# A change to a kernel

A Trainium2 kernel in raw Bass. Each change is traced through the code before it is run; then its result is given, and at the end why.

## The inputs

From the reference program:

~~~python
D_MODEL = 1024
BATCH = 1
SEQ = 512
DEPTH = 2
HG_HEADS = 4
HG_DK = 128
HG_DV = 128
HG_WIDTH = HG_HEADS * HG_DK
HG_CHUNK = 64
AT_HEADS = 8
AT_KV_HEADS = 2
AT_HEAD_DIM = 64
AT_WIDTH = AT_HEADS * AT_HEAD_DIM
AT_KV_WIDTH = AT_KV_HEADS * AT_HEAD_DIM
WINDOW = 128
ATT_BLOCK = 128
N_BRANCH = 2
D_FF = 2816
N_NORMS = 6
EPS = 1e-6
IN_SIZES = (HG_WIDTH, HG_WIDTH, HG_WIDTH, HG_WIDTH,
            AT_WIDTH, AT_KV_WIDTH, AT_KV_WIDTH, D_MODEL, D_MODEL)
D_IN = sum(IN_SIZES)
IN_SPLITS = tuple(int(v) for v in np.cumsum(IN_SIZES)[:-1])
D_BRANCH = 512
D_MIX = 3 * D_BRANCH
A_HEADS = 4
A_QK_DIM = 64
A_V_DIM = 2 * A_QK_DIM
A_QK_COLS = A_HEADS * 2 * A_QK_DIM
A_V_COLS = A_HEADS * A_V_DIM
B_HEADS = 4
B_QK_DIM = 64
B_V_DIM = 128
B_QK_COLS = B_HEADS * B_QK_DIM
B_V_COLS = B_HEADS * B_V_DIM
RET_CHUNK = 128
ROPE_BASE = 10000.0
C_GROUPS = 4
C_GROUP_DIM = D_BRANCH // C_GROUPS
POOL_WINDOWS = (2, 4, 8, 16)
NUM_BUCKETS = 32
MAX_DISTANCE = 128
Q_BLOCK = 128
def setup_inputs(seed=0):
    out = dict(first_inputs(seed))
    for name, value in second_inputs(seed + 1).items():
        if name != "x":
            out[name + "_2"] = value
    return out
def setup_inputs(seed=0):
    import zlib
    import numpy as np
    out = dict(_drawn_inputs(seed))
    spreads = {}
    factors = {'attn_sinks': 2.673, 'diff_subln_w_2': 5.914, 'pool_scale_2': 2.741, 'rel_bias_2': 5.241}
    for name, (base, spread) in spreads.items():
        noise = np.random.default_rng([zlib.crc32(name.encode()), seed]).standard_normal(out[name].shape)
        drawn = base * np.exp(spread * noise) if base else spread * noise
        out[name] = __import__('jax').numpy.asarray(drawn.astype(out[name].dtype))
    for name, factor in factors.items():
        out[name] = (out[name] * factor).astype(out[name].dtype)
    return out
~~~

## The kernel

This version passes the check below. Parts that the changes do not touch are left out, as marked.

~~~python
from contextlib import ExitStack, contextmanager
import numpy as np
import concourse.bass as bass
from concourse import mybir
F32 = mybir.dt.float32
F16 = mybir.dt.float16
I8 = mybir.dt.int8
ALU = mybir.AluOpType
ACT = mybir.ActivationFunctionType
AX = mybir.AxisListType
P = 128
T = 512
# ... lines 13 to 20 left out
LEVELS = (64, 32, 16, 8, 4, 2, 1)
# ... lines 22 to 26 left out
SLOT = 2048
# ... lines 28 to 30 left out
A_HEADS = B_HEADS = 4
# ... lines 32 to 34 left out
MIX_ORDER = [("hf", 0), ("hq", 0), ("hf", 1), ("hi", 0), ("hq", 1), ("aq", 0), ("hg", 0), ("aq", 1), ("hi", 1), ("aq", 2), ("hg", 1), ("aq", 3),
             ("gate", 0), ("ak", 0), ("gate", 1), ("av", 0)] + [("gate", n) for n in range(2, 8)]
MIX_COL = dict(hq=0, hf=512, hi=1024, hg=1536, aq=2048, ak=2560, av=2688, gate=2816)
# ... lines 38 to 44 left out
AHEAD = 4
ATTN_SLOT = (21, 23)
MIX2_ORDER = [("aq", 0), ("ak", 0), ("av", 0), ("aq", 1), ("ak", 1), ("ag", 0), ("av", 1), ("ag", 1), ("cu", 0), ("cu", 1),
              ("bq", 0), ("bk", 0), ("bv", 0), ("bg", 0), ("bv", 1), ("bg", 1), ("cg", 0), ("cg", 1)]
MIX2_COL = dict(aq=0, ak=512, av=1024, ag=1536, bq=2048, bk=2304, bv=2560, bg=3072, cu=3584, cg=4096)
MIX2_UNITS = len(MIX2_ORDER)
MIX2_SLOTS = consecutive((0, 0, 0, 1) + (2,) * 14)
RET_SLOT, POOL_SLOT = 19, 28
# ... lines 53 to 58 left out
FFN_SLOTS, MIX_ALL = 22 + 12, 22 + 4 + 4
U_FFN, U_MIX = FFN_SLOTS - 1, MIX_ALL - 1
ACT_KINDS = ("hf", "hq", "hg", "gate", "ag", "bg", "cg")
def evacuated(n, by_act, order=MIX_ORDER):
    return sum((kind in ACT_KINDS) == by_act for kind, _ in order[:n])
MIX_ACT, MIX_DVE = evacuated(MIX_UNITS, True), evacuated(MIX_UNITS, False)
# ... lines 65 to 71 stand in the diff
PER2 = dict(split=24, land0=32 * 12, land1=32 * 12, hi_split=24, unit_done=23, evac=MIX2_DVE, evac_a=MIX2_ACT, pre_act=2, act_done=2, y_park=4, y_done=4,
            dec_pre=4, dec_done=4, sc_done=16, mx_ready=16, ex_done=16, p_ready=16, pt_done=16,
            pt_ready=16, o_rc=8, o_done=8, o_sq=8, o_ss=8, o_rt=8, o_rb=8, o_cp=8, m_ready=12, rot_ready=2, rot_land=64, ret_done=16, ret_ready=16, pw_land=16,
            pool_sum=1, pool_in=4, pool_done=4, pool_free=1, x_ready=4, rx=4, xn_ready=4, tp_done=8, hh_ready=8, h_ready=8)
SET_UP = dict(pre_act=PER1["pre_act"] + 1, act_done=PER1["act_done"] + 1)
LAST2 = dict(hi_split=21, land0=32 * 10, land1=32 * 11, gp_land=16)
class Tally:
    def __init__(self, **start):
        self.base, self.n, self.l, self.per, self.j, self.jper = dict(start), {}, 0, {}, 0, {}
    def next(self, name, by=1):
        self.n[name] = self.n.get(name, 0) + by
        return self.now(name)
    def now(self, name):
        v = self.base.get(name, 0) + self.n.get(name, 0)
        if self.per.get(name):
            v = self.l * self.per[name] + v
        if self.jper.get(name):
            v = self.j * self.jper[name] + v
        return v
    def at(self, name, count):
        return self.now(name) - self.n.get(name, 0) + count
    @contextmanager
    def layers(self, reg, per, count=DEPTH):
        for k, v in self.n.items():
            self.base[k] = self.base.get(k, 0) + v
        self.n, self.l, self.per = {}, reg, per
# ... lines 98 to 102 left out
        self.n, self.l, self.per = {}, 0, {}
# ... lines 104 to 112 left out
def attn_steps(q):
    found = []
    for kv in range(2):
        n, step = divmod(q - ATTN_SLOT[kv], 3)
        if 0 <= n < NB:
            found.append((step, 2 * n + kv))
    return sorted(found)
def build_program(nc, a, out):
    with ExitStack() as ctx:
        def sb(name, shape, dt=F32):
            return ctx.enter_context(nc.sbuf_tensor(name, shape, dt))
        def sem(name):
            return ctx.enter_context(nc.semaphore(name))
        x = sb("x", [P, NB, D])
        h_hi, h_lo = sb("h_hi", [P, KD, T], F16), sb("h_lo", [P, KD, T], F16)
        stage = sb("stage", [P, 2, SLOT])
# ... lines 129 to 135 left out
        r_post = sb("r_post", [P, T])
# ... lines 137 to 160 left out
        def spare(first):
            v = arena[:, first:first + SLOT].bitcast(F16)
            return v[:, 0:SLOT], v[:, SLOT:]
        first_w = spare(24000), spare(44 * 256)
        sc = f32(53, 8, HT)
        sums = f32(61, 8, HD)
        form = [f32(kb, 4, HT) for kb in (69, 53, 73, 57)]
        tf_hi_t, tf_lo_t = f16(77, 16, HT), f16(85, 16, HT)
# ... lines 169 to 174 stand in the diff
        ohg_hi = [arena[:, 512 * c:512 * c + 256].bitcast(F16) for c in range(4)]
        ohg_lo = [arena[:, 512 * c + 256:512 * c + 512].bitcast(F16) for c in range(4)]
        oat_hi, oat_lo = f16(8, 4, T), f16(12, 4, T)
        mx_hi, mx_lo = f16(16, KD, T), f16(24, KD, T)
        daq, dak, dV, dgs = f32(0, 4, T), f32(8, 4, T), f32(16, NB, T), f32(24, 4, T)
# ... lines 180 to 192 left out
        pu = [ctx.enter_context(nc.psum_tensor(f"pu{i}", [P, T], F32)) for i in range(4)]
        pm = [ctx.enter_context(nc.psum_tensor(f"pm{i}", [P, T], F32)) for i in range(4)]
# ... lines 195 to 202 left out
        land = [sem("land0"), sem("land1")]
# ... lines 204 to 206 left out
        evac = sem("evac")
# ... lines 208 to 211 left out
        x_ready = sem("x_ready")
        y0_sq = sem("y0_sq")
        y_park = sem("y_park")
        y_done = sem("y_done")
        y_sq = sem("y_sq")
        rt = sem("rt")
        rx = sem("rx")
        xn_ready = sem("xn_ready")
# ... lines 220 to 229 left out
        tp_done = sem("tp_done")
        bias_ready = sem("bias_ready")
        gp_land = sem("gp_land")
        hh_ready = sem("hh_ready")
        h_ready = sem("h_ready")
# ... lines 235 to 260 left out
        s_clear = sem("s_clear")
        stored = sem("stored")
        rel_done = sem("rel_done")
        rel_copied = sem("rel_copied")
        bounce = sem("bounce")
        spread = sem("spread")
# ... lines 267 to 272 stand in the diff
        ret_ready = sem("ret_ready")
        pw_land = sem("pw_land")
        pool_free = sem("pool_free")
        pool_sum = sem("pool_sum")
        pool_in = sem("pool_in")
        pool_done = sem("pool_done")
# ... lines 279 to 282 left out
        def _(sp):
# ... lines 284 to 289 left out
            w_in, w_out = tiles(a["w_in"]), tiles(a["w_out"])
            w_bh, w_ba = tiles(a["w_branch_hgrn"]), tiles(a["w_branch_attn"])
            w_in2, w_out2 = tiles(a["w_in_2"]), tiles(a["w_out_2"])
            def half(s, first, src, k, n):
                sp.dma_start(stage[:, s, first:first + k * n].rearrange("p (k n) -> p k n", n=n), src)\
                    .then_inc(land[s], 16)
            def slot_free():
                sp.wait_ge(split, t.next("split"))
            def post_gain(src):
                sp.dma_start(gp[:], src).then_inc(gp_land, 16)
            def down_slot(s, src, first, n, cols):
                slot_free()
                half(s, 0, src[:, first:first + 2, cols], 2, HD)
                half(s, 2 * HD, src[:, first + 2:first + n, cols], n - 2, HD)
            def ffn(l, which):
                with sp.Fori(0, KF // 2) as j, t.steps(j, KF // 2, dict(split=2)):
                    for s in range(2):
                        col = bass.ds(j * 256 + s * P, P)
                        slot_free()
                        half(s, 1024, wg[which][l, :, :, col], KD, P)
                        half(s, 0, wu[which][l, :, :, col], KD, P)
                for i in range(12):
                    cols = slice((i // 6) * HD, (i // 6 + 1) * HD)
                    down_slot(i % 2, wd[which][l], DOWN_FIRST[i % 6], DOWN[i % 6], cols)
                    if i == 1:
                        post_gain(a["post_gains"][l, 2 * which])
            for b in range(2):
                sp.dma_start(x[:, b], x_in[:, b]).then_inc(x_land[b], 16)
            for l in range(DEPTH):
                with t.layers(0, PER1, 1):
# ... lines 320 to 335 stand in the diff
                            half(n % 2, e * 1024, w[l, :, :, n * 256:(n + 1) * 256], 4, 256)
                    for n in range(4):
                        down_slot(n % 2, w_out[l], 4 * (n % 2), 4, slice((n // 2) * HD, (n // 2 + 1) * HD))
                        if n == 1:
                            post_gain(a["post_gains"][l, 1])
                    ffn(l, 1)
            for l in range(DEPTH):
                with t.layers(0, PER2, 1):
                    for n, (kind, part) in enumerate(MIX2_ORDER):
                        first = MIX2_COL[kind] + part * 256
                        slot_free()
                        for e in range(2):
                            half(n % 2, e * 1024, w_in2[l, :, 4 * e:4 * e + 4, first:first + 256], 4, 256)
                        if l == 0 and n == 3:
                            sp.wait_ge(spread, 16 * A_HEADS)
                            sp.wait_ge(tp_done, 8 + 24 * DEPTH)
                            for hd in range(A_HEADS):
                                sp.dma_start(toep[:, hd], bass.AP(rel_copies.tensor, hd * P * 2 * T + P - 1, [[2 * T - 1, P], [1, TW]])).then_inc(toep_land, 16)
                        if n == 4:
                            sp.dma_start(poolw[:], a["pool_w_2"].rearrange("l g c d -> l c g d")[l]).then_inc(pw_land, 16)
                    for n in range(6):
                        down_slot(n % 2, w_out2[l], 4 * (n % 3), 4, slice((n // 3) * HD, (n // 3 + 1) * HD))
            post_gain(a["final_gain"])
            outv = out.rearrange("(b p) d -> p b d", p=P)
            for b in range(NB):
                sp.wait_ge(final, b + 1)
                sp.dma_start(outv[:, b], xn2[:, b]).then_inc(stored, 16)
            sp.wait_ge(stored, 16 * NB)
        @block.tensor
        def _(pe):
            t = Tally(split=2)
            def product(ps, w1, w2, r_hi, r_lo, first, last):
                nc.tensor.matmul(ps, w1, r_hi, start=first, stop=False)
                nc.tensor.matmul(ps, w1, r_lo, start=False, stop=False)
                return nc.tensor.matmul(ps, w2, r_hi, start=False, stop=last)
            def weights(s, at):
                return w_hi[:, s, at:at + P], w_lo[:, s, at:at + P]
            def unit_ready(banks=True):
                pe.wait_ge(split, t.next("split"))
                if banks:
                    pe.wait_ge(evac, t.next("evac"))
            def token_sums(ps, v):
                for b in range(NB):
                    last = nc.tensor.matmul(ps[:, b:b + 1], v[:, b * P:(b + 1) * P], ones[:, 0:1], start=b == 0, stop=b == NB - 1)
                return last
            def over_partitions(ps, col):
                for b in range(NB):
                    last = nc.tensor.transpose(ps[:, b * P:(b + 1) * P], col[:, b:b + 1].to_broadcast([P, P]), ident[:])
                return last
            def in_step(ps, s, at, k):
                for e in range(2):
                    last = product(ps[e][:], *weights(s, at[e]), h_hi[:, k], h_lo[:, k], k == 0, k == KD - 1)
                return last
            def turned(banks, src, hf, g):
                if g >= 2:
                    pe.wait_ge(h_ready, t.now("h_ready") + 4 * hf + g - 1)
# ... lines 392 to 395 left out
                last.then_inc(tp_done, 1)
            def first_units(banks, at, old, src):
                def part(i, g, hf):
                    hcol = slice(hf * HT, (hf + 1) * HT)
# ... lines 400 to 404 left out
                base, ready = t.now("h_ready"), t.now("xn_ready")
                pe.wait_ge(y_park, t.next("y_park", NB))
                t.next("evac", 2)
                pe.wait_ge(split, t.next("split"))
                for g in range(4):
                    pe.wait_ge(h_ready, base + g + 1)
                    part(0, g, 0)
# ... lines 412 to 414 left out
                    if g == 2:
                        pe.wait_ge(xn_ready, ready + 4)
# ... lines 417 to 419 left out
                for g in range(4):
                    pe.wait_ge(h_ready, base + 5 + g)
# ... lines 422 to 432 left out
            def in_at(k):
                first = (k // 4) * 1024 + (k % 4) * 256
# ... lines 435 to 441 left out
            def tail(banks, src, ks, acc, first, last_layer=False):
# ... lines 443 to 446 left out
                for b in range(2):
                    token_part(banks[b], b, 1, ks[1], acc, False, True).then_inc(y_done, 1)
                token_part(banks[2], 2, 0, ks[0], acc, first, False)
                token_part(banks[2], 2, 1, ks[1], acc, False, True).then_inc(y_done, 1)
                token_part(banks[3], 3, 0, ks[0], acc, first, False).then_inc(unit_done, 1)
                if not last_layer:
                    pe.wait_ge(xn_ready, t.now("xn_ready") + 2)
                    turned(banks, src, 0, 0)
                    turned(banks, src, 0, 1)
                token_part(banks[3], 3, 1, ks[1], acc, False, True).then_inc(y_done, 1)
# ... lines 457 to 459 left out
            def fast_unit(s, banks):
# ... lines 461 to 463 left out
                def part(ps, weight, moving, first):
# ... lines 465 to 481 left out
                pe.wait_ge(evac, t.next("evac"))
                part(alpha, gate_low, low(tok0), True).then_inc(prod, 1)
# ... lines 484 to 486 left out
                part(alpha, s2, mixed(1), False).then_inc(prod, 1)
                part(gamma, s1, mixed(0), True).then_inc(prod, 1)
                pe.wait_ge(copied, t.next("copied"))
                part(alpha, s3, mixed(2), False).then_inc(prod, 1)
                pe.wait_ge(copied, t.next("copied"))
                part(gamma, s4, high(tok1), False)
                pe.wait_ge(copied, t.next("copied"))
                part(alpha, up_high, mixed(3), False).then_inc(unit_done, 1)
            def ffn(banks, old):
                first_units(banks, up_at, old, xn)
                for s in range(2):
                    pe.wait_ge(split, t.next("split"))
                    t.next("evac")
# ... lines 500 to 504 left out
                with pe.Fori(0, FAST // 2) as j, t.steps(j, FAST // 2, dict(split=2, evac=2, split_s=2, copied=8)):
# ... lines 506 to 511 left out
                for i in range(10):
                    unit_ready(banks=False)
                    if i < 6:
                        pe.wait_ge(a_ready, t.now("a_ready") + DOWN_FIRST[i] + DOWN[i])
                    if i in (0, 6):
                        pe.wait_ge(evac, t.now("evac") + (2 if i else 1))
# ... lines 518 to 523 left out
            def level_scores(i):
                pe.wait_ge(lev_ready, t.next("lev_ready"))
                pe.wait_ge(lev_taken, t.next("lev_taken"))
                pair, half = i % AHEAD, LEVELS[i]
                late = lev[:, 2 * pair].rearrange("p (n u l) -> p n u l", u=2, l=half)[:, :, 1]
                n = P // (2 * half)
                for b in range(NB):
                    last = nc.tensor.matmul(pm[i % 2][:, b * P // 2:(b + 1) * P // 2].rearrange("p (n l) -> p n l", l=half),
                                            lev[:, 2 * pair + 1, b * P:(b + 1) * P], late[:, b * n:(b + 1) * n], start=True, stop=True)
                last.then_inc(lev_done, 1)
            def diag_scores(hd):
                pe.wait_ge(lev_taken, t.next("lev_taken"))
                for b in range(NB):
                    c = slice(b * P, (b + 1) * P)
                    last = nc.tensor.matmul(pm[1][:, c], hk[:, hd, c], hq[:, hd, c], start=True, stop=True)
                last.then_inc(lev_done, 1)
            def off_scores(hd):
                pe.wait_ge(lev_ready, t.next("lev_ready"))
                if hd:
                    pe.wait_ge(o_ready, t.now("o_ready") + hd)
# ... lines 544 to 546 left out
                for ps, at, kb, qb in ((pm[2], 0, 0, 1), (pm[2], 1, 3, 2), (pm[2], 2, 3, 0),
                                       (pm[3], 0, 1, 2), (pm[3], 1, 1, 0), (pm[3], 2, 2, 3)):
                    last = nc.tensor.matmul(blk(ps, at), blk(k1, kb), blk(q1, qb), start=True, stop=True)
                last.then_inc(off_done, 1)
            def head_out(hd):
                pe.wait_ge(lev_taken, t.now("lev_taken") + 2)
# ... lines 553 to 557 left out
            def head_norm():
                pe.wait_ge(o_sq, t.next("o_sq"))
                token_sums(pm[3], sq[:, 0]).then_inc(o_ss, 1)
            def head_scale(ps):
                pe.wait_ge(o_rc, t.next("o_rc"))
                over_partitions(ps, r_col[:, NB:]).then_inc(o_rb, 1)
# ... lines 564 to 579 stand in the diff
                pe.wait_ge(p_ready, t.next("p_ready"))
                for c in range(4):
                    for kb in range(2 if n else 1):
                        at = (c % 2) * 256 + kb * P
                        last = nc.tensor.transpose(pm[2 * kv + c // 2][:, at:at + P], L[:, 4 * kv + c, kb * P:(kb + 1) * P], ident[:])
                last.then_inc(pt_done, 1)
            def attn_out(h):
                n, kv = divmod(h, 2)
                pe.wait_ge(pt_ready, t.next("pt_ready"))
                nk = 2 if n else 1
                for c in range(4):
                    r = slice((c % 2) * 64, (c % 2) * 64 + 64)
                    for kb in range(nk):
                        last = nc.tensor.matmul(pm[2 * kv][r, (c // 2) * P:(c // 2 + 1) * P],
                                                av[:, n + 1 - nk + kb, kv * 64:kv * 64 + 64], PT[:, 4 * kv + c, kb * P:(kb + 1) * P],
# ... lines 595 to 623 left out
            def token_unit(s, width, blocks=range(NB)):
                for b in blocks:
                    c = slice(b * P, (b + 1) * P)
                    ps = pu[2 * s + b // 2][:, (b % 2) * 256:(b % 2) * 256 + width]
                    for k in range(KD):
                        at = (k // 4) * 4 * width + (k % 4) * width
                        w1, w2 = w_hi[:, s, at:at + width], w_lo[:, s, at:at + width]
                        last = product(ps, h_hi[:, k, c], h_lo[:, k, c], w1, w2, k == 0, k == KD - 1)
                return last
            def mixer():
                first_v, first_a = t.now("evac") + 2, t.now("evac_a")
                def mix_banks_free(n):
                    by_act, by_dve = evacuated(n - 1, True), evacuated(n - 1, False)
                    if by_act:
                        pe.wait_ge(evac_a, first_a + by_act)
                    if by_dve:
                        pe.wait_ge(evac, first_v + by_dve)
                t.next("evac", MIX_DVE - 2)
                t.next("evac_a", MIX_ACT)
                first_units(set_a, in_at, set_b, xn)
                for n, (kind, _) in list(enumerate(MIX_ORDER))[2:]:
# ... lines 645 to 648 left out
                    if kind in ("hi", "av"):
                        token_unit(s, 256 if kind == "hi" else P).then_inc(unit_done, 1)
                    elif kind in ("ak", "aq"):
# ... lines 652 to 669 left out
                for slots, (n, e) in zip(LAST_SLOTS, ((0, 0), (0, 1), (1, 0), (1, 1))):
                    if e == 0:
                        unit_ready()
                        pe.wait_ge(evac_a, first_a + MIX_ACT - 1 + n)
                        pe.wait_ge(o_ready, t.now("o_ready"))
# ... lines 675 to 688 left out
                for i in range(2):
                    unit_ready(banks=False)
                    if i == 0:
                        pe.wait_ge(evac, t.now("evac") + 1)
                    for at, k in slot_ks[i]:
                        pe.wait_ge(m_ready, t.now("m_ready") + k + 1)
# ... lines 695 to 697 left out
                pe.wait_ge(evac, t.now("evac") + 2)
                tail(set_b, xn, slot_ks, acc, True)
                t.next("m_ready", KD)
            def scores2(i):
                if i >= 2:
                    pe.wait_ge(pt_ready, t.at("pt_ready", i - 1))
                if i % 4 == 2 and i > 2:
                    pe.wait_ge(o_sq, t.now("o_sq"))
# ... lines 706 to 725 left out
            def head_norm2(ps):
                pe.wait_ge(o_sq, t.next("o_sq"))
                token_sums(ps, sq[:, 0]).then_inc(o_ss, 1)
# ... lines 729 to 736 left out
            def mixer2_slot(q):
                if q in (5, 9, 13, 17):
                    pe.wait_ge(pt_ready, t.next("pt_ready", 4))
                    pe.wait_ge(p_ready, t.now("p_ready"))
                    if q < 17:
                        pe.wait_ge(p_ready, t.now("p_ready") + 1)
# ... lines 743 to 764 left out
                if 0 <= hd < B_HEADS and step == 1:
                    pe.wait_ge(ret_ready, t.next("ret_ready", NB))
                    if hd % 2 == 0:
                        pe.wait_ge(evac, t.at("evac", 2 + evacuated(MIX2_ORDER.index(("bv", hd // 2)) + 1, False, MIX2_ORDER)))
# ... lines 769 to 784 left out
            def mixer2(l):
# ... lines 786 to 789 left out
                for n, (kind, _) in list(enumerate(MIX2_ORDER))[2:]:
# ... lines 791 to 796 left out
                    pe.wait_ge(evac, t.at("evac", 2 + evacuated(n - 1, False, MIX2_ORDER)))
# ... lines 798 to 814 left out
                for i in range(4):
                    unit_ready(banks=False)
                    if i == 0:
                        pe.wait_ge(evac, t.now("evac") + 2)
                        pe.wait_ge(evac_a, t.now("evac_a"))
                    for n, (at, k) in enumerate(slot_ks[i % 3]):
                        if i < 3:
                            pe.wait_ge(m_ready, t.now("m_ready") + 4 * i + n + 1)
# ... lines 823 to 839 left out
            pe.wait_ge(xn_ready, 2)
# ... lines 841 to 851 left out
        def _(v):
# ... lines 853 to 855 left out
            v.sem_inc(evac, 2)
            v.sem_inc(y_park, NB)
# ... lines 858 to 893 left out
            def park(banks, q):
                v.wait_ge(gp_land, t.next("gp_land", 16))
                for b in range(NB):
                    v.wait_ge(y0_sq, t.next("y0_sq"))
                    V.scalar_tensor_tensor(out=y0g[:, b], in0=banks[b][:], scalar=DS, in1=gp[:, 0:HD], op0=ALU.mult, op1=ALU.mult).then_inc(y_park, 1)
                v.drain()
                V.tensor_scalar(st[:, 0], st[:, 0], q / D, q * EPS, ALU.mult, ALU.add).then_inc(bias_ready, 1)
            def post(banks, b):
                v.wait_ge(y_sq, t.next("y_sq"))
                y1g = ta[:, b % 2]
                V.scalar_tensor_tensor(out=y1g, in0=banks[b][:], scalar=DS, in1=gp[:, HD:], op0=ALU.mult, op1=ALU.mult)
                v.wait_ge(rt, t.next("rt"))
# ... lines 906 to 909 left out
                V.scalar_tensor_tensor(out=x[:, b, HD:], in0=y1g, scalar=r, in1=x[:, b, HD:], op0=ALU.mult, op1=ALU.add).then_inc(x_ready, 1)
            def plain(banks, b):
                v.wait_ge(y_done, t.next("y_done"))
                V.scalar_tensor_tensor(out=x[:, b, HD:], in0=banks[b][:], scalar=DS, in1=x[:, b, HD:], op0=ALU.mult, op1=ALU.add).then_inc(x_ready, 1)
            def pre(src, b):
                v.wait_ge(rx, t.next("rx"))
# ... lines 916 to 918 left out
                V.tensor_scalar(src[:, b], x[:, b], r, None, ALU.mult).then_inc(xn_ready, 1)
            def split_h(banks, hf, g, gain):
                v.wait_ge(hh_ready, t.next("hh_ready"))
# ... lines 922 to 924 left out
                last.then_inc(h_ready, 1)
# ... lines 926 to 945 left out
            def plain_evac(banks, f, s):
                t.next("unit_done")
                v.wait_ge(act_done, t.next("act_done"))
                V.scalar_tensor_tensor(out=tb[:, s], in0=banks[2 * s + 1][:], scalar=DS * ASCALE, in1=tc[:, s], op0=ALU.mult, op1=ALU.mult).then_inc(evac, 1)
# ... lines 950 to 979 left out
            def weight_sums(s):
                up_low, up_high, gate_low, gate_high = (stage[:, s, 512 * i:512 * (i + 1)] for i in range(4))
                s1, s2, s3, s4 = (sums[:, 4 * s + i] for i in range(4))
                v.wait_ge(land[s], t.next(f"land{s}", 32))
# ... lines 984 to 1009 left out
            def gated(s, banks):
                v.wait_ge(act_done, t.next("act_done"))
                V.scalar_tensor_tensor(out=tb[:, s, 0:HT], in0=banks[0][:, 0:HT], scalar=DS * ASCALE, in1=tc[:, s, 0:HT], op0=ALU.mult, op1=ALU.mult)
                V.scalar_tensor_tensor(out=tb[:, s, HT:], in0=sc[:, 4 * s + 2], scalar=DS * ASCALE, in1=tc[:, s, HT:],
                                       op0=ALU.mult, op1=ALU.mult).then_inc(evac, 1)
# ... lines 1015 to 1022 left out
            def ffn(banks, old, gain, layer=None):
# ... lines 1024 to 1051 left out
                for s in range(2):
                    f = slice(KF - 2 + s, KF - 1 + s)
# ... lines 1054 to 1069 left out
            def first_exponents(i):
                half = LEVELS[i]
                gb = hG[:, 0].rearrange("p (n l) -> p n l", l=2 * half)
                V.tensor_tensor(lev[:, 2 * i].rearrange("p (n l) -> p n l", l=2 * half), gb,
                                gb[:, :, half - 1:half].to_broadcast([P, T // (2 * half), 2 * half]), ALU.subtract).then_inc(lev_pre, 1)
# ... lines 1075 to 1103 left out
            def levels(*ps):
                for p in ps:
# ... lines 1106 to 1108 left out
                for p in ps:
# ... lines 1110 to 1124 left out
                v.drain()
                V.tensor_tensor(ohg_lo[hd], tc[:, 0], ohg_hi[hd], ALU.subtract).then_inc(o_ready, 1)
            def attn_softmax(h):
                n, kv = divmod(h, 2)
                w = P if n == 0 else 2 * P
                mine, mx, neg, sink = (slice(at + 4 * kv, at + 4 * kv + 4) for at in (0, 0, 8, 16))
                v.wait_ge(sc_done, t.next("sc_done"))
                for c in range(4):
                    ps = pm[2 * kv + c // 2][:, (c % 2) * 256:(c % 2) * 256 + w]
                    V.scalar_tensor_tensor(out=L[:, 4 * kv + c, 0:w], in0=cst[:, K_DIST + 2 * P - w:K_DIST + 2 * P],
                                           scalar=-2.0 ** -(4 * kv + c + 1.0), in1=ps, op0=ALU.mult, op1=ALU.add)
                v.drain()
                V.reduce_max(small[:, mx], L[:, mine, 0:w], AX.X)
                v.drain()
                sinks = lp[:, C_SINK + 4 * kv:C_SINK + 4 * kv + 4]
                V.tensor_tensor(small[:, mx], small[:, mx], sinks, ALU.max)
                v.drain()
# ... lines 1142 to 1144 left out
            def attn_probs(h):
                n, kv = divmod(h, 2)
                w = P if n == 0 else 2 * P
                sink, total = (slice(at + 4 * kv, at + 4 * kv + 4) for at in (16, 24))
# ... lines 1149 to 1153 left out
                for hd in range(4 * kv, 4 * kv + 4):
                    last = V.tensor_scalar(L[:, hd, 0:w], L[:, hd, 0:w], small[:, 24 + hd:25 + hd], None, ALU.mult)
                last.then_inc(p_ready, 1)
            def attn_low(h):
                n, kv = divmod(h, 2)
                v.wait_ge(at_hi, t.next("at_hi"))
                c = slice(n * P, (n + 1) * P)
                V.scalar_tensor_tensor(out=oat_lo[:, 2 * kv:2 * kv + 2, c], in0=pm[2 * kv][:, 0:2 * P].rearrange("p (c t) -> p c t", c=2),
                                       scalar=ASCALE, in1=oat_hi[:, 2 * kv:2 * kv + 2, c], op0=ALU.mult, op1=ALU.subtract).then_inc(at_ready, 1)
# ... lines 1163 to 1191 left out
            def mixer():
                pending = False
                first_a = t.now("evac_a")
                lo(1)
                for n, (kind, part) in enumerate(MIX_ORDER):
# ... lines 1197 to 1209 left out
                    if kind in ("hi", "av"):
                        w = P if kind == "av" else 256
                        for b in range(NB):
                            dst = av[:, b] if kind == "av" else hV[:, b, part * 256:(part + 1) * 256]
                            last = normed(dst, banks[b // 2][:, (b % 2) * 256:(b % 2) * 256 + w])
                        last.then_inc(evac, 1)
                    elif kind == "ak":
                        normed(ak, banks[0][:]).then_inc(evac, 1)
                    elif kind == "aq":
                        normed(aq[:, part], banks[0][:], 0.125).then_inc(evac, 1)
# ... lines 1220 to 1244 left out
                for n in range(4):
# ... lines 1246 to 1251 left out
                    last.then_inc(evac, 1)
# ... lines 1253 to 1315 left out
            def softmax2(i):
# ... lines 1317 to 1324 left out
                first = 3 * P - b * P
# ... lines 1326 to 1341 left out
            def split_out2(k):
# ... lines 1343 to 1345 left out
                V.tensor_tensor(out2_lo[k], r_post[:], out2_hi[k], ALU.subtract).then_inc(m_ready, 1)
# ... lines 1347 to 1352 left out
            def mixer2_slot(q, between):
# ... lines 1354 to 1369 left out
                if 0 <= hd < B_HEADS and step == 0:
                    v.wait_ge(dec_done, t.next("dec_done"))
                    for b in range(NB):
                        v.wait_ge(ret_done, t.next("ret_done"))
                        first = 3 * P - b * P
                        V.tensor_tensor(AT[:, b], pm[b][:], dec[:, first:first + T], ALU.mult).then_inc(ret_ready, 1)
# ... lines 1376 to 1401 left out
            def evacuate2(l, n):
                kind, part = MIX2_ORDER[n]
# ... lines 1404 to 1411 left out
                if kind in ("av", "bv"):
                    dst, first = dV if kind == "av" else bV, part * 256
                    for b in range(NB):
                        last = normed(dst[:, b, first:first + 256], banks[b // 2][:, (b % 2) * 256:(b % 2) * 256 + 256])
                    last.then_inc(evac, 1)
                elif kind in ("aq", "bk"):
# ... lines 1418 to 1420 left out
                    last.then_inc(evac, 1)
                    if kind == "bk":
                        v.drain().then_inc(rot_ready, 1)
                elif kind not in ACT_KINDS:
# ... lines 1425 to 1432 left out
                    last.then_inc(evac, 1)
            def mixer2(l):
# ... lines 1435 to 1456 left out
                for i in range(4):
                    v.wait_ge(unit_done, t.next("unit_done"))
                    if i == 2:
                        for b in range(NB):
                            V.scalar_tensor_tensor(out=x[:, b, 0:HD], in0=pu[b][:], scalar=DS, in1=x[:, b, 0:HD], op0=ALU.mult, op1=ALU.add).then_inc(y_park, 1)
# ... lines 1462 to 1474 left out
            def scaled(b):
                v.wait_ge(rx, t.next("rx"))
# ... lines 1477 to 1510 left out
        def _(s_):
            t = Tally(evac=2)
            A = nc.scalar
            def hi(s, n=SLOT):
                s_.wait_ge(land[s], t.next(f"land{s}", 32))
                s_.wait_ge(unit_done, t.next("unit_done"))
                A.activation(w_hi[:, s, 0:n], stage[:, s, 0:n], ACT.Copy, scale=WSCALE).then_inc(hi_split, 1)
            def hi_after_tail():
                s_.wait_ge(land[1], t.next("land1", 32))
                A.activation(w_hi[:, 1], stage[:, 1], ACT.Copy, scale=WSCALE).then_inc(hi_split, 1)
            def hi_first(i):
                s_.wait_ge(land[i], t.next(f"land{i}", 32))
                A.activation(first_w[i][0], stage[:, i], ACT.Copy, scale=WSCALE).then_inc(hi_split, 1)
# ... lines 1524 to 1528 left out
            def squares(banks):
                for b in range(NB):
                    A.activation(sq[:, b % 2], banks[b][:], ACT.Square, scale=DS, accum_out=st[:, 0, b:b + 1]).then_inc(y0_sq, 1)
                    if b % 2:
                        s_.drain()
            def post(banks, b, q):
                s_.wait_ge(y_done, t.next("y_done"))
                A.activation(sq_flat[:, 0:HD], banks[b][:], ACT.Square, scale=DS, accum_out=st[:, 1, b:b + 1]).then_inc(y_sq, 1)
# ... lines 1537 to 1539 left out
                root(st[:, 2, b:b + 1], st[:, 1, b:b + 1], q / D, st[:, 0, b:b + 1]).then_inc(rt, 1)
            def pre_sums(b):
                A.activation(sq_flat, x[:, b], ACT.Square, accum_out=st[:, 3, b:b + 1])
                s_.drain()
                root(st[:, 4, b:b + 1], st[:, 3, b:b + 1], 1.0 / D).then_inc(rx, 1)
            def pre(b):
                s_.wait_ge(x_ready, t.next("x_ready"))
                pre_sums(b)
            def split_h(banks, hf, g, gain):
                s_.wait_ge(tp_done, t.next("tp_done"))
# ... lines 1550 to 1552 left out
                last.then_inc(hh_ready, 1)
# ... lines 1554 to 1574 left out
            def ffn(banks, old, gain, set_up=False):
# ... lines 1576 to 1594 left out
                def gated_high(s, f):
                    s_.wait_ge(evac, t.next("evac"))
                    A.activation(a_hi[:, f], tb[:, s].unsqueeze(1), ACT.Copy).then_inc(ah_ready, 1)
                def step(s, f, plain=False):
                    alpha, beta, gamma = sets[s]
                    s_.wait_ge(land[1 - s], t.next(f"land{1 - s}", 32))
                    if plain:
                        s_.wait_ge(evac, t.next("evac"))
# ... lines 1603 to 1623 left out
                s_.wait_ge(evac, t.next("evac"))
                gate_act(old, 0)
                s_.wait_ge(land[0], t.next("land0", 32))
# ... lines 1627 to 1629 left out
                t.next("evac", PLAIN - 2)
                with s_.Fori(0, FAST // 2 - 1) as j, t.steps(j, FAST // 2 - 1, dict(unit_done=2, land0=32, land1=32, pre_act=2, prod=8, s_ready=2, evac=2)):
                    step(1, bass.ds(j * 2 + PLAIN, 1))
                    step(0, bass.ds(j * 2 + PLAIN + 1, 1))
                for s in range(2):
# ... lines 1635 to 1641 left out
                    gated_high(s, slice(KF - 2 + s, KF - 1 + s))
# ... lines 1643 to 1666 left out
            def mixer_slot(q):
# ... lines 1668 to 1684 left out
                for step, h in reversed(attn_steps(q)):
                    n, kv = divmod(h, 2)
                    w = P if n == 0 else 2 * P
                    if step == 0:
                        s_.wait_ge(mx_ready, t.next("mx_ready"))
                        for hd in range(4 * kv, 4 * kv + 4):
                            A.activation(L[:, hd, 0:w], L[:, hd, 0:w], ACT.Exp, bias=small[:, 8 + hd:9 + hd], accum_out=small[:, 24 + hd:25 + hd])
                        A.activation(small[:, 16 + 4 * kv:20 + 4 * kv], small[:, 16 + 4 * kv:20 + 4 * kv], ACT.Exp).then_inc(ex_done, 1)
                    elif step == 1:
                        s_.wait_ge(pt_done, t.next("pt_done"))
                        for b in range(2):
                            last = A.activation(PT[:, 4 * kv + 2 * b:4 * kv + 2 * b + 2, 0:w],
                                                pm[2 * kv + b][:].rearrange("p (h c) -> p h c", h=2)[:, :, 0:w], ACT.Copy)
                        last.then_inc(pt_ready, 1)
                    else:
                        s_.wait_ge(at_done, t.next("at_done"))
# ... lines 1701 to 1706 stand in the diff
                    banks = set_a[2 * (n % 2):2 * (n % 2) + 2] if n < 2 else pu[2 * (n % 2):2 * (n % 2) + 2]
                    if n == 2:
                        for p in range(AHEAD):
                            decays(p)
                    if n < 2:
# ... lines 1712 to 1717 stand in the diff
                                last = A.activation(dst[:, e], banks[e][:], ACT.Sigmoid, scale=sign * DS)
                        last.then_inc(evac_a, 1)
                        act(tb[:], ta[:], ACT.Ln)
                    elif kind in ("hq", "hg"):
                        for e in range(2):
                            last = A.activation(dict(hq=hq, hg=hgs)[kind][:, 2 * part + e], banks[e][:], ACT.Silu, scale=DS)
                        last.then_inc(evac_a, 1)
                    elif kind == "gate":
                        for e in range(2):
                            last = A.activation(gates[:, 2 * part + e], banks[e][:], ACT.Tanh, scale=0.5 * DS)
# ... lines 1728 to 1739 left out
            def copy_scale(ps):
                s_.wait_ge(o_rb, t.next("o_rb"))
                A.activation(r_post[:], ps[:], ACT.Copy).then_inc(o_cp, 1)
            def mixer2_slot(q):
# ... lines 1744 to 1752 left out
                if q in (5, 9, 13, 17) or (0 <= ret < B_HEADS and step == 1):
                    ps, k = (pm[1], (q - 5) // 4) if q < RET_SLOT else (pm[0], A_HEADS + ret)
# ... lines 1755 to 1757 left out
                    A.activation(sq[:, 0], ps[:], ACT.Square)
                    A.activation(tc[:, k % 2], ps[:], ACT.Copy).then_inc(o_sq, 1)
# ... lines 1760 to 1772 left out
            def mixer2(l):
                hi_after_tail()
                for n, (kind, part) in enumerate(MIX2_ORDER):
# ... lines 1776 to 1779 left out
                    if kind in ACT_KINDS:
                        for e in range(2):
                            last = A.activation(dict(ag=dgs, bg=bgs, cg=cgs)[kind][:, 2 * part + e], pu[2 * (n % 2) + e][:], ACT.Silu, scale=DS)
# ... lines 1783 to 1820 left out
            s_.wait_ge(land[0], t.next("land0", 32))
            A.activation(w_hi[:, 0], stage[:, 0], ACT.Copy, scale=WSCALE).then_inc(hi_split, 1)
# ... lines 1823 to 1833 left out
        def _(g):
# ... lines 1835 to 1837 left out
            def exponents(p):
                hd, i = divmod(p, 8)
                if i < len(LEVELS):
                    half = LEVELS[i]
# ... lines 1842 to 1862 left out
            def ladder(gr, w):
                src, lo_, hi_ = cu[:, gr], 0, T + 2 * PAD
                k, half = 0, 1
                while True:
# ... lines 1867 to 1875 left out
                    src, k, half = lad[k], 1 - k, 2 * half
# ... lines 1877 to 1882 left out
            def h_forms(bias_rows=False):
                _, two, three, four = range(4)
                g.wait_ge(h_ready, t.at("h_ready", t.n.get("h_ready", 0) + 4))
# ... lines 1886 to 1891 left out
                g.wait_ge(h_ready, t.next("h_ready", 8))
# ... lines 1893 to 1905 left out
            g.wait_ge(tp_done, 8 + 24 * DEPTH)
# ... lines 1907 to 1960 left out
    for k, half in enumerate(LEVELS):
# ... lines 1962 to 1978 left out
~~~

## The check

Each version is built for the chip and then run in the instruction-level simulator with its race detector on. The run must end, and the outputs must be finite and agree with the reference within bounds. A version can fail by a data race, a semaphore race, a deadlock, NaN or inf, wrong values, a read of memory that it has not written, or a refusal by the build. The simulator fills memory that was never written with NaN and refuses most reads of bytes that still belong to an earlier tile. The race detector takes semaphore waits and drains, with what follows from them, as order. Queue order serves between TensorE's matmuls and transposes, except in the row-tile case below; on another engine it does not order a compute instruction's write after an earlier compute instruction's read, whatever the distance. It also counts as data races, when nothing orders them, two engines on one PSUM bank and 32-partition quadrant, reads included; two matmuls from different row tiles of one tiling mode into one bank and quadrant; and two Pool instructions in which different Q7 cores both read or both write the same 16 partitions, the cores being counted from each operand's start partition. A wait on an engine's compute instruction covers its earlier compute instructions. Most reads of SBUF or PSUM bytes last written under another tensor's name are refused, padding included.

## Change 1, to the kernel above

~~~diff
--- before.py
+++ after.py
@@ -65,7 +65,7 @@
 MIX2_ACT, MIX2_DVE = evacuated(MIX2_UNITS, True, MIX2_ORDER), evacuated(MIX2_UNITS, False, MIX2_ORDER)
 PER1 = dict(split=98, land0=32 * 49, land1=32 * 49, hi_split=98, unit_done=95, evac=44 + MIX_DVE + 4, evac_a=MIX_ACT, a_ready=44, pre_act=2 + 2 * FAST, act_done=46,
             prod=8 * FAST, copied=8 * FAST, s_ready=2 * FAST, s_split=2 * FAST, split_s=2 * FAST, ah_ready=2 * FAST, tf_ready=8, tf_hi=8, forms_ready=2, wh_ready=6,
-            y0_sq=12, y_park=12, y_done=12, y_sq=12, rt=12, x_ready=12, rx=12, xn_ready=12, tp_done=24, hh_ready=24, h_ready=24,
+            y0_sq=12, y_park=12, y_done=12, y_sq=12, rt=12, ak_land=32, x_ready=12, rx=12, xn_ready=12, tp_done=24, hh_ready=24, h_ready=24,
             bias_ready=3, gp_land=48,
             lev_pre=32, lev_exp=32, lev_done=32, off_done=4, o_done=4, o_ss=4, o_rt=4, o_rc=4, o_rb=4, sc_done=8, mx_ready=8, ex_done=8, pt_done=8,
             at_done=8, at_hi=8, s_clear=1, g_ready=2, lev_ready=32, lev_taken=32, off_taken=4, o_sq=4, o_ready=4, at_ready=8, p_ready=8, pt_ready=8, m_ready=8)
@@ -169,6 +169,7 @@
         hq, hk, hG, hV, hgs = f32(0, 4, T), f32(8, 4, T), f32(16, 4, T), f32(24, NB, T), f32(32, 4, T)
         aq, ak, av = f32(40, 4, T), f32(48, T), f32(50.5, NB, P)
         gates = f32(53, 16, T)
+        ak_other = r_post[:]
         lev = f32(77, 2 * AHEAD, T)
         S = f32(93, NB, T)
         L, PT = f32(85, AT_HEADS, 256), f32(93, AT_HEADS, 256)
@@ -267,6 +268,7 @@
         toep_land = sem("toep_land")
         rot_ready = sem("rot_ready")
         rot_land = sem("rot_land")
+        ak_land = sem("ak_land")
         dec_pre = sem("dec_pre")
         dec_done = sem("dec_done")
         ret_done = sem("ret_done")
@@ -320,16 +322,10 @@
                     ffn(l, 0)
                     for i, (kind, part) in enumerate(MIX_ORDER):
                         slot_free()
-                        if kind == "aq":
-                            for g in range(2):
-                                col = MIX_COL[kind] + (4 * g + part) * 64
-                                sp.dma_start(stage[:, i % 2, 0:1024].rearrange("p (k n) -> p k n", n=P)[:, :, g * 64:g * 64 + 64],
-                                             w_in[l, :, :, col:col + 64]).then_inc(land[i % 2], 16)
-                        else:
-                            n = P if kind in ("ak", "av") else 256
-                            first = MIX_COL[kind] + part * n
-                            for e in (1, 0):
-                                half(i % 2, e * 4 * n, w_in[l, :, 4 * e:4 * e + 4, first:first + n], 4, n)
+                        n = P if kind in ("aq", "ak", "av") else 256
+                        first = MIX_COL[kind] + part * n
+                        for e in (1, 0):
+                            half(i % 2, e * 4 * n, w_in[l, :, 4 * e:4 * e + 4, first:first + n], 4, n)
                     for n in range(4):
                         slot_free()
                         for e, w in enumerate((w_bh, w_ba)):
@@ -564,16 +560,18 @@
             def attn_scores(h):
                 n, kv = divmod(h, 2)
                 if h == 0:
+                    pe.wait_ge(ak_land, t.next("ak_land", 32))
                     pe.wait_ge(lev_taken, t.now("lev_taken") + 2)
                 elif h == 1:
                     pe.wait_ge(o_ready, t.now("o_ready") + HG_HEADS)
                 else:
                     pe.wait_ge(at_ready, t.next("at_ready"))
                 w = P if n == 0 else 2 * P
-                r = slice(64 * kv, 64 * kv + 64)
-                for c in range(4):
+                for c in (0, 3, 2, 1):
+                    r = slice(64 * (c % 2), 64 * (c % 2) + 64)
+                    keys = ak if c % 2 == kv else ak_other
                     last = nc.tensor.matmul(pm[2 * kv + c // 2][:, (c % 2) * 256:(c % 2) * 256 + w],
-                                            aq[r, c, n * P:(n + 1) * P], ak[r, (n + 1) * P - w:(n + 1) * P], start=True, stop=True)
+                                            aq[r, 2 * kv + c // 2, n * P:(n + 1) * P], keys[r, (n + 1) * P - w:(n + 1) * P], start=True, stop=True)
                 last.then_inc(sc_done, 1)
             def attn_transpose(h):
                 n, kv = divmod(h, 2)
@@ -1701,6 +1699,7 @@
                         A.activation(oat_hi[:, 2 * kv:2 * kv + 2, n * P:(n + 1) * P], pm[2 * kv][:, 0:2 * P].rearrange("p (c t) -> p c t", c=2),
                                      ACT.Copy, scale=ASCALE).then_inc(at_hi, 1)
             def mixer():
+                first_v = t.now("evac")
                 t.next("evac", MIX_DVE + 4)
                 hi_after_tail()
                 for n, (kind, part) in enumerate(MIX_ORDER):
@@ -1712,6 +1711,10 @@
                         s_.wait_ge(unit_done, t.next("unit_done"))
                     else:
                         hi(n % 2)
+                    if kind == "ak":
+                        s_.wait_ge(evac, first_v + evacuated(n + 1, False))
+                        for g in range(2):
+                            A.dma_start(ak_other[64 * g:64 * g + 64], ak[64 * (g ^ 1):64 * (g ^ 1) + 64]).then_inc(ak_land, 16)
                     if kind == "hf":
                         for dst, sign in ((tb, 1.0), (tc, -1.0)):
                             for e in range(2):
~~~

### Trace

1. The diff, hunk by hunk.
 - `PER1` gains `ak_land=32`.
 - `ak_other = r_post[:]`: a new name for the SBUF tensor `r_post`, `[128, 512]` fp32.
 - A new semaphore `ak_land`.
 - The SP weight loads of `aq` become two contiguous halves with n = 128 into `stage[:, i % 2]`, counting on `land[i % 2]`.
 - `attn_scores`: a wait on `ak_land`, the order `(0, 3, 2, 1)`, row slice by `c % 2`, query tile `2 * kv + c // 2`, keys from `ak` or `ak_other`; output banks `pm[2*kv + c//2]` unchanged.
 - ACT `mixer`: `first_v = t.now("evac")`.
 - ACT at unit `ak`: a wait on `evac`, then two DMAs `ak` to `ak_other`, each adding 16 to `ak_land`.

2. The count of `ak_land`. Two DMAs of 16 make 32 per layer, and the PE waits with `t.next("ak_land", 32)` once, at h == 0. The wait can only pass when both DMAs have added their full 16, because 32 is the whole total for the layer. The Trainium skill's DMA page warns that intermediate values of a shared semaphore say nothing; the value used here is not intermediate. `PER1` holds the same 32, so the next layer asks for 64. The count agrees.

3. The `aq` loads. Before, part p held columns of heads p and 4+p, in column halves 0 and 64. Now `first = 2048 + part * 128`, so part 0 holds heads 0 and 1, part 1 heads 2 and 3, part 3 heads 6 and 7. The halves land at `e * 512` with 4 k-steps of 128 each: k-step 4 sits at 512, which equals 4 * 128 in the old `(k n)` view with n = 128. The bytes per k-step keep their place. The number of DMAs on `land` stays two, 32 per unit, as `PER1`'s `land0=32 * 49` needs. Closed.

4. The head mapping in the scores. Does head 4*kv + c find its query? Head 4*kv + c lies in tile (4*kv + c)//2 = `2*kv + c//2`, partitions 64*(c % 2) onward. For kv = 1, c = 3: head 7, tile 3, rows 64 to 127. Correct. The keys of group kv lie in `ak` rows 64*kv. For `c % 2 == kv` the rows match in `ak`. Otherwise the swapped copy is used: `ak_other[64*g]` takes `ak[64*(g ^ 1)]`, so for kv = 0, c = 1, rows 64 to 127 of `ak_other` hold `ak` rows 0 to 63, group 0. Values are right for all eight pairs. Softmax still reads column `(c % 2) * 256` of `pm[2*kv + c//2]`, which is where the product for c goes.

5. Who writes `ak` before the DMA reads it? DVE: `normed(ak, banks[0][:]).then_inc(evac, 1)`. `ak` is `MIX_ORDER` index 13, and ACT waits for `first_v + evacuated(14, False)`. Units not in `ACT_KINDS` among the first 14 are hi, aq, aq, hi, aq, aq, ak: indices 3, 5, 7, 8, 9, 11, 13, so 7. The seventh increment is the `ak` one. ACT's tally starts with `evac=2`, while the PE, starting from nothing, writes `t.now("evac") + 2`; the bases agree. The wait covers the write.

6. Can ACT's new wait close a cycle with DVE? At n = 13 ACT has already issued `hi` and so waited for the unit before blocking, and DVE needs the `ak` product. Some of DVE's lines between evacuations (1197 to 1209) are left out, so a cycle cannot be excluded or shown from the printed lines.

7. Is `r_post` free in this mixer? The printed writer is `copy_scale`, counted by `o_cp`, which appears in `PER2` and not in `PER1`; the printed reader is `split_out2`. Both belong to the second program part. Lines that might use it in the first part are left out. The copy is SBUF to SBUF, issued from ACT, 64 partitions, legal for a DMA.

8. The PE side of the new order. Which array rows and banks does each matmul use? Contraction K = 64, so each matmul occupies the row tile where its operands start, by the skill's tensor-engine page on tile positions. Output M = 128 query partitions: all four quadrants. For h = 0, kv = 0:
 - c = 0: rows 0 to 63, bank `pm[0]`, columns 0 to 127.
 - c = 3: rows 64 to 127, bank `pm[1]`, columns 256 to 383.
 - c = 2: rows 0 to 63, bank `pm[1]`, columns 0 to 127.
 - c = 1: rows 64 to 127, bank `pm[0]`, columns 256 to 383.
 Before the change, `r = slice(64 * kv, 64 * kv + 64)` kept all four on one row tile.

9. Does anything order c = 3 against c = 2? They are neighbours in the queue, from row tiles 64 and 0 of one 64-row tiling, into the same bank `pm[1]` and the same four quadrants. No wait stands between them: the only waits of `attn_scores` precede the loop, and only the last matmul carries `then_inc(sc_done, 1)`. The check states that queue order does not serve two TensorE matmuls from different row tiles of one tiling mode in one bank and quadrant, and that such a pair, when nothing orders it, is a data race. The skill's PSUM page says the same of the chip: different row tiles may not access one bank at the same time, software must keep them apart, and the collision raises an error at 4 or more fp32 columns per matmul. Disjoint columns, 256 on against 0 on, therefore do not help.

10. Does the chosen order save the other pair? c = 0 and c = 1 both write `pm[0]`, from tiles 0 and 64. c = 0 precedes c = 2 on one tile, and c = 3 precedes c = 1 on the other, yet no printed edge joins the two chains. The order separates banks only between steps one and two and between steps three and four; the middle step puts two row tiles on `pm[1]`.

11. Middle and last trips. h = 3 (n = 1, kv = 1): w = 256, c = 3 and c = 2 both fill `pm[3]`, columns 256 to 511 and 0 to 255, from tiles 64 and 0. h = 7 repeats this. All eight calls contain the pair, in both layers, independent of how the other engines are scheduled.

12. Weighing. Counts, head mapping and the `ak` copy's ordering hold. A deadlock through the new `evac` wait and another use of `r_post` rest on unprinted lines and stay only possible. The pair c = 3, c = 2 is present on every schedule at the first `attn_scores(0)`. The forecast is a data race reported as two row tiles writing one PSUM bank and quadrant.

Verdict before the run: it fails with a data race (chance of passing: 7 in 100).

### Result

The version failed with a data race.

~~~text
PsumBankConflict: PSUM bank conflict (core 0): PE WRITE(pm1) and the earlier PE WRITE(pm1) both use PSUM bank 5, partitions 0-31, and nothing orders them: the earlier instruction is PE instruction #3556 and engine PE is only synchronized with PE instructions through #3526. PSUM collision: two Tensor Engine matmuls from different row tiles (stationary operands at SBUF partitions 64 and 0, tiling mode 64x128) write the same PSUM bank quadrant (partitions 0-127 and 0-127) without ordering. The PE array runs different row tiles of one tiling mode concurrently; on trn2 this is NRT error 1004 (PSUM_COLLISION) at 4 or more fp32 columns per matmul and silently wrong sums at 1-2 columns.
Prior Instruction I-3110 :  PE Matmult out=[dt.float32@pm1_set+256:[[512, 128], [1, 128]]] in=[dt.float32@r_post_set+32768:[[512, 64], [1, 128]], dt.float32@arena_set+1677824:[[26048, 64], [1, 128]]] start_tensor_calc=True stop_tensor_calc=True tile_size=(64, 128) tile_position=(64, 0) 
Current Instruction I-3111 :  PE Matmult out=[dt.float32@pm1_set:[[512, 128], [1, 128]]] in=[dt.float32@arena_set+12288:[[26048, 64], [1, 128]], dt.float32@arena_set+10752:[[26048, 64], [1, 128]]] start_tensor_calc=True stop_tensor_calc=True tile_size=(64, 128) tile_position=(0, 0) 
~~~

## Trying a fix

Step 9 found this. I-3110 is c = 3 at h = 0, tile_position (64, 0), `pm1` +256; I-3111 is c = 2, tile_position (0, 0), `pm1` +0. Each row tile needs its own bank: `c % 2` must choose it, in the scores and in the softmax's read.

~~~diff
--- before.py
+++ after.py
@@ -571,5 +571,5 @@
                     r = slice(64 * (c % 2), 64 * (c % 2) + 64)
                     keys = ak if c % 2 == kv else ak_other
-                    last = nc.tensor.matmul(pm[2 * kv + c // 2][:, (c % 2) * 256:(c % 2) * 256 + w],
+                    last = nc.tensor.matmul(pm[2 * kv + c % 2][:, (c // 2) * 256:(c // 2) * 256 + w],
                                             aq[r, 2 * kv + c // 2, n * P:(n + 1) * P], keys[r, (n + 1) * P - w:(n + 1) * P], start=True, stop=True)
                 last.then_inc(sc_done, 1)
@@ -1129,5 +1129,5 @@
                 v.wait_ge(sc_done, t.next("sc_done"))
                 for c in range(4):
-                    ps = pm[2 * kv + c // 2][:, (c % 2) * 256:(c % 2) * 256 + w]
+                    ps = pm[2 * kv + c % 2][:, (c // 2) * 256:(c // 2) * 256 + w]
                     V.scalar_tensor_tensor(out=L[:, 4 * kv + c, 0:w], in0=cst[:, K_DIST + 2 * P - w:K_DIST + 2 * P],
                                            scalar=-2.0 ** -(4 * kv + c + 1.0), in1=ps, op0=ALU.mult, op1=ALU.add)
~~~

Rows 0 to 63 now write only `pm[2 * kv]` and rows 64 to 127 only `pm[2 * kv + 1]`, for every h, and the softmax reads each head where its product lies. No count changes, and the existing waits cover both banks. The transposes keep their own layout, since they start from `L`. The risk left is a hidden use of `r_post` or another fault in left-out lines that the first message masked. Chance of passing: 86 in 100.

The patched version passed the check.

The run confirms that both hunks together clear the check; neither was tested alone, and the patched version was not run on a chip. The patch cures the fault by placement: it adds no wait, and the swapped key copy and contiguous `aq` loads stay. It gives up nothing of the change; `for c in (0, 3, 2, 1):` stays, though keeping the row tiles on separate banks does not depend on that order. The printed lines show no other place to mend.

## Why change 1 failed

By the check, queue order does not serve two TensorE matmuls from different row tiles of one tiling mode in one bank and quadrant, so, since each output here spans all four quadrants, the two row tiles must use different banks or a wait or an explicit drain must part them. Before the change, `r = slice(64 * kv, 64 * kv + 64)` kept a call on one row tile, and the two `kv` values use different banks. A chip would be harmed: the Trainium skill's PSUM page measures an error for such writes at these widths, 128 or 256 columns.

The trace in hindsight. Step 9 decided it: "neighbours in the queue, from row tiles 64 and 0", with nothing between.

Recounted: the seven evacuations of step 5 (indices 3, 5, 7, 8, 9, 11, 13), the 32 of step 2 and the head mapping of step 4 all hold.

Steps 6 and 7 rested on left-out lines and said so. The patched version keeps the `evac` wait, the two DMAs and `ak_other = r_post[:]`, so the check finds neither a deadlock nor a conflict over `r_post`; this settles nothing for the chip.

To carry over. When a change puts matmuls on different row tiles, list bank, quadrants and row tile for each and check that no two unsynchronised ones from different row tiles of one tiling mode share a PSUM bank and quadrant; disjoint columns or issue order do not help.
